# A change to a kernel

A Trainium2 kernel in raw Bass. Each change is traced through the code before it is run; then its result is given, and at the end why.

## The inputs

From the reference program:

~~~python
D_MODEL = 1024
BATCH = 1
SEQ = 512
DEPTH = 1
DEC_BATCH = 8
DEC_SEQ = 8
PAST_LEN = 1024
PAGE_SIZE = 128
N_HEADS = 16
N_KV_HEADS = 4
HEAD_DIM = D_MODEL // N_HEADS
GROUP = N_HEADS // N_KV_HEADS
WINDOW = 128
ATTN_BLOCK = WINDOW
D_ATTN = N_HEADS * HEAD_DIM
D_KV = N_KV_HEADS * HEAD_DIM
REC_HEADS = 8
REC_DK = 128
REC_DV = D_MODEL // REC_HEADS
D_REC_K = REC_HEADS * REC_DK
D_REC_V = REC_HEADS * REC_DV
REC_CHUNK = 64
D_FF = 4 * D_MODEL
N_MOD = 6
EPS = 1e-6
MASK_VALUE = -1e30
IN_SIZES = (D_ATTN, D_KV, D_KV, D_REC_K, D_REC_K, D_REC_V, D_REC_V, D_MODEL, D_MODEL)
IN_COLS = sum(IN_SIZES)
kernel_name = 'hybrid_swa_sink_alibi_hgrn2_adaln_step'
_drawn_inputs = setup_inputs
def setup_inputs(seed: int = 0) -> dict:
    key = jax.random.key(seed)
    ks = jax.random.split(key, 22)
    w_buf = min(WINDOW, PAST_LEN)
    def nrm(k, shape, scale):
        return jax.random.normal(k, shape, jnp.float32) * scale
    return {
        'x_prompt': nrm(ks[0], (BATCH, SEQ, D_MODEL), 1.0),
        'x_sample': nrm(ks[1], (DEC_BATCH, DEC_SEQ, D_MODEL), 1.0),
        'cache_win_k': nrm(ks[2], (DEPTH, DEC_BATCH, w_buf, N_KV_HEADS, HEAD_DIM), 1.0),
        'cache_win_v': nrm(ks[3], (DEPTH, DEC_BATCH, w_buf, N_KV_HEADS, HEAD_DIM), 1.0),
        'state_hgrn': nrm(ks[4], (DEPTH, DEC_BATCH, REC_HEADS, REC_DK, REC_DV), 0.3),
        'c_prompt': nrm(ks[5], (BATCH, D_MODEL), 1.0),
        'c_sample': nrm(ks[6], (DEC_BATCH, D_MODEL), 1.0),
        'norm_mix': 1.0 + nrm(ks[7], (DEPTH, D_MODEL), 0.02),
        'norm_mlp': 1.0 + nrm(ks[8], (DEPTH, D_MODEL), 0.02),
        'w_ada': nrm(ks[9], (DEPTH, D_MODEL, N_MOD * D_MODEL), 0.5 * D_MODEL ** -0.5),
        'b_ada': nrm(ks[10], (DEPTH, N_MOD * D_MODEL), 0.02),
        'w_in': nrm(ks[11], (DEPTH, D_MODEL, IN_COLS), D_MODEL ** -0.5),
        'attn_sinks': nrm(ks[12], (DEPTH, N_HEADS), 0.5),
        'hgrn_lb_logits': nrm(ks[13], (DEPTH, D_REC_K), 0.5),
        'hgrn_norm': 1.0 + nrm(ks[14], (DEPTH, D_REC_V), 0.02),
        'w_out': nrm(ks[15], (DEPTH, D_MODEL, D_MODEL), D_MODEL ** -0.5),
        'w_up': nrm(ks[16], (DEPTH, D_MODEL, D_FF), D_MODEL ** -0.5),
        'w_down': nrm(ks[17], (DEPTH, D_FF, D_MODEL), D_FF ** -0.5),
        'final_norm': 1.0 + nrm(ks[18], (D_MODEL,), 0.02),
    }
def setup_inputs(seed=0):
    import zlib
    import numpy as np
    out = dict(_drawn_inputs(seed))
    spreads = {}
    factors = {'state_hgrn': 8.0,
     'norm_mix': 2.82,
     'norm_mlp': 6.358,
     'attn_sinks': 29.853,
     'hgrn_norm': 8.0,
     'final_norm': 8.563}
    for name, (base, spread) in spreads.items():
        noise = np.random.default_rng([zlib.crc32(name.encode()), seed]).standard_normal(out[name].shape)
        drawn = base * np.exp(spread * noise) if base else spread * noise
        out[name] = __import__('jax').numpy.asarray(drawn.astype(out[name].dtype))
    for name, factor in factors.items():
        out[name] = (out[name] * factor).astype(out[name].dtype)
    return out
~~~

## The kernel

This version passes the check below. Parts that the changes do not touch are left out, as marked.

~~~python
import concourse.bass as bass
from concourse import mybir
from contextlib import ExitStack
F32 = mybir.dt.float32
F32R = mybir.dt.float32r
U8 = mybir.dt.uint8
ALU = mybir.AluOpType
ACT = mybir.ActivationFunctionType
AX = mybir.AxisListType
P = 128
DM = 1024
KT = DM // P
SEQ = 512
NB, NT = 8, 8
SMP = NB * NT
TOK = SEQ + SMP
HALF = TOK // 2
TT = SEQ // P
HEADS, KV, HD = 16, 4, 64
GRP = HEADS // KV
WIN = 128
# ... lines 22 to 24 left out
UC = 256
UW = KT * UC
NSEQ = 1 + NB
SEG = dict(q=0, k=1024, v=1280, rq=1536, rf=2560, ri=3584, rg=4608, ga=5632, gr=6656)
LEVELS = (64, 32, 16, 8, 4, 2, 1)
NL = len(LEVELS)
QSCALE = 0.5 * P ** -0.5
LEAST = 1e-19
VN = dict(mix=0, mlp=8, hgrn=16, fin=24, lb=32, bada=40)
NVEC = 88
def units():
    w_in = [("k", 0), ("v", 0)] + [("q", i) for i in range(4)]
    for p in (0, 1):
        w_in += [("rf", p), ("rq", p), ("ri", p)]
    w_in += [("ga", i) for i in range(4)]
    for p in (2, 3):
        w_in += [("rf", p), ("rq", p), ("ri", p)]
    for p in range(4):
        w_in += [("gr", p), ("rg", p)]
    out = [("ada", i) for p in range(4) for i in (p, p + 4)]
    rest = [("ada", i) for i in range(8, 20)]
# ... lines 46 to 50 left out
    out += [("ada", i) for i in range(20, 24)]
# ... lines 52 to 55 left out
UNITS = units()
NTILES = dict(ada=1, v=5, ri=5, dn=4)
READER = dict(ada="dve", k="act", v="act", q="act", rf="act", ri="act", ga="act", gr="act", up="act",
              rq="tanh", rg="tanh", out="dve", dn="dve")
CHUNKS = dict(ada=1, v=2, ri=2, dn=2)
SUMMED = 4
CG = 32
# ... lines 63 to 69 stand in the diff
JOINT = (("k", 0), ("up", 0))
class Tile:
    def __init__(self, t, u, kind, i, n, split):
        self.t, self.u, self.kind, self.i, self.n, self.split = t, u, kind, i, n, split
        self.pair = t % 2 + (2 if u < FRONT else 0)
def tiles():
    out, split = [], 0
    for u, (kind, i) in enumerate(UNITS):
        for n in range(NTILES.get(kind, 2)):
            out.append(Tile(len(out), u, kind, i, n, split))
        split += kind != "ada"
    return out
TILES = tiles()
SPLITS = [u for u, (kind, _) in enumerate(UNITS) if kind != "ada"]
LAST = {u: max(x.t for x in TILES if x.u == u) for u in range(len(UNITS))}
TANH = [x.t for x in TILES if x.kind in ("rq", "ga", "gr", "rg")]
def count_read(t, reader):
    if reader == "tanh":
        return TANH.index(t) + 1
# ... lines 89 to 94 left out
def attention_slots():
    for s in range(PREP, STEPS + 3):
        ev = []
# ... lines 98 to 102 left out
            ev += [("a_probs", s - 1), ("a_take", s - 1)]
        if s < STEPS:
            ev = [("a_score", s)] + ev + [("a_max", s), ("a_exp", s)]
# ... lines 106 to 148 stand in the diff
    first = {}
    for x in TILES:
        first.setdefault((x.kind, x.i), x.t)
    work = [[prep_slots(), first["q", 0], first["rf", 0]],
            [attention_slots(), first["rf", 0], first["ga", 0]],
            [hgrn_slots(0), first["ga", 0], first["rf", 2]],
            [hgrn_slots(1), first["ga", 0], first["rf", 3]],
            [hgrn_slots(2), first["rf", 3], first["gr", 0]],
            [hgrn_slots(3), first["gr", 0], first["gr", 2]]]
# ... lines 158 to 165 left out
    k_tile = TILES[first["k", 0]]
    for p in range(FRONT // 2):
# ... lines 168 to 173 left out
            yield ("ada_sum", x)
            yield ("evac", x)
        if p == 0:
# ... lines 177 to 182 stand in the diff
            yield ("mm", k_tile, p - 1)
    pending = None
    for x in TILES[FRONT:]:
# ... lines 186 to 189 left out
        if pending and joint:
            yield ("ada_sum", pending)
            yield ("evac", pending)
            pending = None
        if x.kind == "ada" and x.i == 20:
            n = SPLITS.index(UNITS.index(("up", 1)))
            yield ("hi", n)
            for q in range(4):
                yield ("lo", n, q)
            yield ("load", AFTER[SPLITS[n]])
        if x.kind == "ada" and x.i == 21:
# ... lines 201 to 203 left out
                yield ("modulate", 1, k)
        if x.kind == "q" and x.n == 0 and x.i == 1:
            yield ("tables",)
# ... lines 207 to 213 stand in the diff
            if x.kind == "rq" and x.n == 0 and c == 0:
                yield ("scan", x.i)
            at = x.n * CHUNKS.get(x.kind, 4) + c
            if at < 4 and (x.kind, x.i) != ("up", 0) and x.kind != "ada" and x.split + 1 < len(SPLITS):
                if at == 0:
                    yield ("hi", x.split + 1)
                yield ("lo", x.split + 1, at)
                if at == 3 and SPLITS[x.split + 1] in AFTER:
                    yield ("load", AFTER[SPLITS[x.split + 1]])
            yield from slot(x.t)
        if x.kind == "ada":
            yield ("ada_part", x)
# ... lines 226 to 233 stand in the diff
            yield ("masks",)
        if x.kind == "out":
            yield ("stats", 1, 2 * x.i + x.n)
# ... lines 237 to 240 left out
def program(nc, a, o):
    w_in, w_ada = a["w_in"][0], a["w_ada"][0]
    spill = nc.dram_tensor("residual", [P, KT * TOK], F32).ap()
    ctx = ExitStack()
    with ctx:
        def sb(name, shape, dt=F32, stack=ctx):
            return stack.enter_context(nc.sbuf_tensor(name, shape, dt))
        def sem(name):
            return ctx.enter_context(nc.semaphore(name))
        ident = sb("ident", [P, P])
        ones = sb("ones", [P, P])
        levels = sb("levels", [P, NL, HALF], U8)
        resets = sb("resets", [P, TOK], U8)
        own_seq = sb("own_seq", [SMP, NB])
        vec = sb("vec", [P, NVEC])
# ... lines 256 to 258 left out
        part = [sb(f"part{i}", [P, UC]) for i in range(2)]
# ... lines 260 to 262 left out
        lb = sb("lb", [P, KT])
# ... lines 264 to 270 left out
        raw = [sb(f"raw{i}", [P, UW]) for i in range(2)]
        wR = [sb(f"wR{i}", [P, 2, UW], F32R) for i in range(2)]
        xT = sb("xT", [P, KT, TOK])
        attnT = xT
        def stage(*tensors):
            st, out = ExitStack(), []
            for name, shape in tensors:
                out.append(sb(name, shape, F32, st))
            st.close()
            return out
        ZS = [2 * TOK, 2 * TOK, 2 * TOK, 5 * UC]
        (xn, cn, cgate, vrow, *ada) = stage(
# ... lines 283 to 296 stand in the diff
            g_names += [(f"b{s}", [P, 2, TOK]), (f"kr{s}", [P, 2, TOK]), (f"qs{s}", [P, 2, TOK]), (f"rv{s}", [P, TT + 1, UC])]
        (b0, kr0, qs0, rv0, b1, kr1, qs1, rv1, orec, D0, D1, D2, qt0, qt1, kt0, kt1, att, kh, eb, qh, khT, S, S0, S1, vblk) = stage(
            *g_names, ("orec", [P, KT, TOK]), ("D0", [P, TOK]), ("D1", [P, TOK]), ("D2", [P, TOK]), ("qt0", [P, HALF]), ("qt1", [P, HALF]),
# ... lines 300 to 306 left out
        (_, *late, xhat1) = stage(("gap3", [P, KT * 2 * TOK]), *[(f"late{i}", [P, UW]) for i in range(len(LATE))], ("xhat1", [P, KT, TOK]))
        xhat = [xhat0, xhat1]
        (_, ysb) = stage(("gap2", [P, KT * 2 * TOK]), ("ysb", [P, TT + 1, DM]))
        PS = ctx.enter_context(nc.psum_tensor("PS", [P, 8, 512], F32))
        A = [PS[:, 4 + i, :] for i in range(4)]
# ... lines 312 to 314 left out
        s_raw = [sem(f"s_raw{i}") for i in range(2)]
# ... lines 316 to 321 left out
        s_mm = sem("s_mm")
        s_act_free = sem("s_act_free")
        s_dve_free = sem("s_dve_free")
# ... lines 325 to 330 stand in the diff
        s_xe = sem("s_xe")
        s_hs = sem("s_hs")
        s_xr, s_mod, s_hhi, s_hlo = sem("s_xr"), sem("s_mod"), sem("s_hhi"), sem("s_hlo")
# ... lines 334 to 342 left out
        s_D, s_E, s_Qt, s_Kt, s_lv, s_pred = (sem(n) for n in ("s_D", "s_E", "s_Qt", "s_Kt", "s_lv", "s_pred"))
# ... lines 344 to 347 left out
        s_dss, s_sn = sem("s_dss"), sem("s_sn")
# ... lines 349 to 352 left out
        s_dve, s_act, s_pool = sem("s_dve"), sem("s_act"), sem("s_pool")
        def ordered(eng, own, start=None):
            seen = dict(start or {})
            def done(ins, s=None, by=1):
                s = own if s is None else s
                seen[s] = seen.get(s, 0) + by
                ins.then_inc(s, by)
                eng.wait_ge(s, seen[s])
            return done
        def pair_of(x):
            return PS[:, 2 * x.pair:2 * x.pair + 2, 0:HALF]
# ... lines 364 to 371 left out
        def weights(x, part, k, c0, cols=P):
            w = wR[split_index(x.split)]
            width = 512 if x.kind == "dn" else UC
# ... lines 375 to 380 left out
        def raw_loads(u):
            return sum(64 if UNITS[v][0] == "q" else 16 for v in RING if v <= u and SLOT[v] == SLOT[u])
        def prompt_step(s):
            hp, n = divmod(s - SAMP, TT)
# ... lines 385 to 388 left out
        def _(sp):
            sp.dma_start(cn[:], a["c"]).then_inc(s_const, 16)
            sp.dma_start(vrow[:], a["vectors"]).then_inc(s_const, 16)
            sp.dma_start(ident[:], a["k_ident"]).then_inc(s_const, 16)
# ... lines 393 to 402 stand in the diff
                    d = raw[SLOT[u]][:].rearrange("p (k j g c) -> p k j g c", j=2, g=2, c=HD)
                    for j in range(2):
                        for g in range(2):
                            h = (2 * (i // 2) + g) * GRP + 2 * (i % 2) + j
                            sp.dma_start(d[:, :, j, g, :], w_in[:, h * HD:(h + 1) * HD].rearrange("(k p) c -> p k c", p=P)).then_inc(s, 16)
                    return
                if kind == "dn":
# ... lines 410 to 417 stand in the diff
                    src = a["w_up"][0][:, i * UC:(i + 1) * UC]
                else:
                    at = SEG[kind] + i * UC
                    src = w_in[:, at:at + UC]
                sp.dma_start(dst, src.rearrange("(k p) c -> p k c", p=P)).then_inc(s, 16)
            def front_loads():
# ... lines 424 to 426 left out
                for u in range(FRONT):
                    at = UNITS[u][1] * UC
# ... lines 429 to 435 stand in the diff
                sp.dma_start(Kc[:], a["cache_win_k"][0].rearrange("b w h d -> w b (h d)")).then_inc(s_cache, 16)
                sp.dma_start(Vc[:], a["cache_win_v"][0].rearrange("b w h d -> w b (h d)")).then_inc(s_cache, 16)
            def table_loads():
                sp.dma_start(biasS[:], a["k_bias_s"]).then_inc(s_tables, 16)
                sp.dma_start(sink_s[:], a["sink_rows"]).then_inc(s_tables, 16)
                sp.dma_start(dist[:].rearrange("p a b -> p (a b)"), a["k_dist"]).then_inc(s_tables, 16)
# ... lines 442 to 445 left out
                sp.dma_start(resets_f[:], a["k_resets"]).then_inc(s_tables, 16)
                sp.dma_start(levels_f[:], a["k_levels"]).then_inc(s_tables, 16)
# ... lines 448 to 455 stand in the diff
                    cache_loads()
                elif ev == "tables":
                    table_loads()
                elif ev == "win":
# ... lines 460 to 463 left out
                    sp.dma_start(o["win_v_prompt"][0][0].rearrange("w h d -> w (h d)"), V[:, TT - 1, :]).then_inc(s_win, 16)
                    for b in range(NB):
                        rows = slice(b * NT, (b + 1) * NT)
                        sp.dma_start(o["win_k_sample"][0][b, WIN - NT:WIN].rearrange("w h d -> w (h d)"), probs[1][rows, 0:KV * HD]).then_inc(s_win, 16)
                        sp.dma_start(o["win_v_sample"][0][b, WIN - NT:WIN].rearrange("w h d -> w (h d)"), V[rows, TT, :]).then_inc(s_win, 16)
                elif ev == "g_start":
                    r = x[0]
# ... lines 471 to 476 stand in the diff
                    sp.dma_start(S0[:], a["state_hgrn"][0][:, r].rearrange("b k v -> k b v")).then_inc(s_s0, 16)
                elif ev == "g_norm":
                    r = x[0]
                    sp.wait_ge(s_sn, 2 * (r + 1))
# ... lines 481 to 483 left out
                elif ev == "evac" and x[0].kind == "rg" and x[0].t == LAST[x[0].u] and x[0].i == 3:
# ... lines 485 to 489 left out
                    for i, u in enumerate(LATE):
                        at = UNITS[u][1] * UC
                        sp.dma_start(late[i][:].rearrange("p (k c) -> p k c", c=UC),
                                     w_ada[:, at:at + UC].rearrange("(k p) c -> p k c", p=P)).then_inc(s_late[i], 16)
                elif ev == "final":
                    for n in range(KT // 2):
                        sp.wait_ge(s_yc, 4 * (n + 1))
                        lo, hi = n * 2 * P, (n + 1) * 2 * P
                        sp.dma_start(o["y_prompt"][0].rearrange("(i p) d -> p i d", p=P)[:, :, lo:hi], ysb[:, 0:TT, lo:hi]).then_inc(s_store, 16)
                        sp.dma_start(o["y_sample"].rearrange("b t d -> (b t) d")[:, lo:hi], ysb[0:SMP, TT, lo:hi]).then_inc(s_store, 16)
# ... lines 500 to 503 left out
        def _(pe):
            state = {"stat": 0}
            def front():
                pe.wait_ge(s_const, 3 * 16)
                pe.transpose(PS[:, 0, 0:NVEC], vrow[:, :], ident[0:NVEC, 0:NVEC]).then_inc(s_pe_front, 1)
                pe.wait_ge(s_dve_front, 1)
# ... lines 510 to 513 left out
                pe.wait_ge(s_dve_front, 3)
# ... lines 515 to 525 left out
            def stats(n):
                pe.wait_ge(s_acc, (n + 1) * SUMMED)
                for k, src in [(0, rb)] + [(k, square(k)) for k in range(SUMMED + 1, KT)]:
                    if k:
                        pe.wait_ge(s_sq, n * KT + k + 1)
                    for h in range(2):
                        mm = pe.matmul(PS[:, stats_bank(n) + h, 0:HALF], ones[:], src[:, h * HALF:(h + 1) * HALF], start=(k == 0), stop=(k == KT - 1))
                mm.then_inc(s_stat, 1)
            def tile_part(x, c):
                b0_, b1_ = 2 * x.pair, 2 * x.pair + 1
                if c == 0:
                    if x.t >= 2 and x.u != FRONT:
                        y = TILES[x.t - 2]
                        reader = READER[y.kind]
                        pe.wait_ge(dict(act=s_act_free, dve=s_dve_free, tanh=s_tused)[reader], count_read(y.t, reader))
                    if x.kind == "ada" and x.u < FRONT:
                        pe.wait_ge(s_ada[x.u], 16)
# ... lines 543 to 553 stand in the diff
                    mm.then_inc(s_mm, 1)
                    return
                if x.kind in ("v", "ri"):
                    for k in range(4 * c, 4 * c + 4):
                        lhs = [hR[:, part, k * TOK + x.n * P:k * TOK + (x.n + 1) * P] for part in range(2)]
                        for n, (l, w) in enumerate(((0, 0), (0, 1), (1, 0))):
                            mm = pe.matmul(PS[:, b0_, 0:UC], lhs[l], weights(x, w, k, 0, UC),
                                           start=(k == 0 and n == 0), stop=(k == KT - 1 and n == 2))
                    if c == 1:
                        mm.then_inc(s_mm, 1)
                    return
                if (x.kind, x.i) in JOINT:
                    if x.n:
                        return
                    if c == 0 and x.u != FRONT:
                        y = TILES[x.t - 1]
                        pe.wait_ge(dict(act=s_act_free, dve=s_dve_free, tanh=s_tused)[READER[y.kind]], count_read(y.t, READER[y.kind]))
                    for k in (2 * c, 2 * c + 1):
                        pe.wait_ge(s_hlo, (KT if x.kind == "up" else 0) + k + 1)
                        for m in range(2):
                            for h in range(2):
                                for n, (w, r) in enumerate(((0, 0), (0, 1), (1, 0))):
                                    rhs = hR[:, r, k * TOK + h * HALF:k * TOK + (h + 1) * HALF]
                                    mm = pe.matmul(PS[:, 2 * ((x.pair + m) % 2) + h, 0:HALF], weights(x, w, k, m * P), rhs,
                                                   start=(k == 0 and n == 0), stop=(k == KT - 1 and n == 2))
                    if c == 3:
                        mm.then_inc(s_mm, 2)
# ... lines 581 to 586 left out
                for k in ks:
# ... lines 588 to 598 left out
                    for n, (w, r) in enumerate(((0, 0), (0, 1), (1, 0))):
                        mm = pe.matmul(PS[:, 2 * x.pair + h, 0:HALF], weights(x, w, k, col), rhs[r],
                                       start=(k == 0 and n == 0), stop=(k == last and n == 2))
                if c == CHUNKS.get(x.kind, 4) - 1:
                    mm.then_inc(s_mm, 1)
            def ada_sum(x):
                n = ADA.index(x.u)
                pe.wait_ge(s_part, n + 1)
                for m in range(2):
                    mm = pe.matmul(PS[:, 2 * x.pair + 1, m * NSEQ:(m + 1) * NSEQ], part[n % 2][:, m * P:(m + 1) * P], collect[:], start=True, stop=True)
                mm.then_inc(s_asum, 1)
            def a_score(s):
                if s >= 1:
                    pe.wait_ge(s_max, s)
                if s < PREP:
                    if s == 0:
                        pe.wait_ge(s_cache, 2 * 16)
                        pe.wait_ge(s_dve_free, FRONT)
# ... lines 617 to 683 left out
            def g_diag(r):
                k, q = KR[r // 2 % 2], QS[r // 2 % 2]
                pe.wait_ge(s_tused, TANH.index(LAST[UNITS.index(("rq", r // 2))]) + 1)
                pe.wait_ge(s_otc, STEPS - PREP)
                if r:
                    pe.wait_ge(s_sn, 2 * r)
# ... lines 690 to 722 left out
            def g_sample(r, h):
# ... lines 724 to 729 left out
            def g_out(r):
                v, e = RV[r // 2 % 2], (r % 2) * P
                pe.wait_ge(s_pred, (r + 1) * NL)
# ... lines 733 to 759 left out
            for ev, *x in walk():
# ... lines 761 to 788 left out
                elif ev == "g_sample":
                    g_sample(*x)
# ... lines 791 to 798 left out
        def _(act):
            done = ordered(act, s_act)
            seen = {"tanh": 0}
# ... lines 802 to 812 stand in the diff
                if n:
                    act.wait_ge(s_x2, (n - 1) * KT + k + 1)
                if k == KT - 1:
                    act.preload_act_table(ACT.Ln)
                done(act.activation(square(k)[:], xT[:, k, :], ACT.Square), s_sq)
            def rms(bank, size, signal):
                for h in range(2):
                    done(act.activation(rb[:, h * HALF:(h + 1) * HALF], PS[:, bank + h, 0:HALF], ACT.Ln, scale=1.0 / size, bias=eps[:, 0:1]))
                done(act.activation(rb[:], rb[:], ACT.Exp, scale=-0.5), signal)
# ... lines 822 to 840 left out
            def evac(x):
                src = pair_of(x)
                if READER[x.kind] == "dve":
                    return
                act.wait_ge(s_mm, x.t + 1)
                if x.kind in ("k", "q"):
                    dst = kT[:, x.n, :] if x.kind == "k" else qT[:, 2 * x.i + x.n, :]
                    done(act.activation(halves(dst), src, ACT.Copy), s_act_free)
                elif x.kind in ("v", "ri"):
                    rows = P if x.n < TT else SMP
                    dst = V if x.kind == "v" else RV[x.i % 2]
                    done(act.activation(dst[0:rows, x.n, :], PS[0:rows, 2 * x.pair, 0:UC], ACT.Copy), s_act_free)
                elif x.kind == "rf":
# ... lines 854 to 858 left out
                    done(act.activation(halves(tmp[x.n][:]), src, ACT.Sigmoid), s_act_free)
                    if x.n == 1:
                        for e in range(2):
                            r = 2 * x.i + e
                            act.wait_ge(s_clamp, r + 1)
                            done(act.activation(tmp[e][:], tmp[e][:], ACT.Ln, scale=omlb[:, r:r + 1], bias=lb[:, r:r + 1]), s_ln)
                elif x.kind in ("rq", "ga", "gr", "rg"):
# ... lines 866 to 870 left out
                    done(act.activation(halves(tmp[2 + n % 2][:]), src, ACT.Tanh, scale=0.5), s)
                elif x.kind == "up":
# ... lines 873 to 876 left out
                    done(act.activation(halves(t), src, ACT.Relu), s_act_free)
                    done(act.activation(t, t, ACT.Square), s_sq2)
            def a_exp(s):
# ... lines 880 to 882 left out
                if s < SAMP:
                    done(act.activation(p[:, 0:P + SMP], p[:, 0:P + SMP], ACT.Exp, bias=m[:, 1, 0:1], accum_out=m[:, 3, 0:1]))
                    done(act.activation(m[:, 2, 0:1], m[:, 2, 0:1], ACT.Exp), s_exp)
                    return
                k0 = prompt_step(s)[3][0] * P
                for e in range(2):
                    t = p[:, e * 2 * P + k0:(e + 1) * 2 * P]
                    done(act.activation(t, t, ACT.Exp, bias=m[:, 1, e:e + 1], accum_out=m[:, 3, e:e + 1]))
                done(act.activation(m[:, 2, :], m[:, 2, :], ACT.Exp), s_exp)
            def a_take(s):
# ... lines 893 to 895 left out
                if s < SAMP:
                    done(act.activation(probsT[:, 0:P], A[1][:, 0:P], ACT.Copy))
                    done(act.activation(probsT[0:SMP, P:2 * P], A[1][0:SMP, P:2 * P], ACT.Copy), s_ptc)
                    return
                k0 = prompt_step(s)[3][0] * 2 * P
                done(act.activation(probsT[:, k0:4 * P], A[1][:, k0:4 * P], ACT.Copy), s_ptc)
            def a_put(s):
# ... lines 903 to 905 left out
                if s < SAMP:
                    b = s - PREP
                    src = A[3][0:HD, 0:P].rearrange("p (k e t) -> p k e t", e=2, t=NT)
                    cols = slice(SEQ + b * NT, SEQ + (b + 1) * NT)
                    done(act.activation(attnT[0:HD, :, cols], src[:, :, 0, :], ACT.Copy))
                    done(act.activation(attnT[HD:P, :, cols], src[:, :, 1, :], ACT.Copy), s_otc)
# ... lines 912 to 914 left out
            def g_exp(r, l):
                m, i = LEVELS[l], r * NL + l
                n = TOK if m < NT else SEQ
                act.wait_ge(s_D, i + 1)
                d = D[i % 3][:, 0:n].rearrange("p (a m) -> p a m", m=2 * m)
# ... lines 920 to 925 stand in the diff
            def g_keys(r):
                act.wait_ge(s_kt, r + 1)
# ... lines 928 to 940 left out
            for ev, *x in walk():
# ... lines 942 to 961 left out
                elif ev == "g_exp":
                    g_exp(*x)
                elif ev == "g_hats":
                    g_hats(*x)
# ... lines 966 to 972 left out
        def _(dve):
# ... lines 974 to 979 left out
            def front():
# ... lines 981 to 984 left out
                dve.wait_ge(s_act_front, 1)
                done(dve.scalar_tensor_tensor(cn[:], cgate[:], 1.0, cn[:], ALU.add, ALU.mult))
                done(dve.tensor_scalar(cn[:], cn[:], 0.5, None, ALU.mult), s_dve_front)
                dve.wait_ge(s_pe_front, 1)
# ... lines 989 to 1001 stand in the diff
                done(dve.tensor_tensor(lb[:], omlb[:], omlb[:], ALU.subtract))
                done(dve.tensor_scalar(omlb[:], lb[:], -1.0, 1.0, ALU.mult, ALU.add))
# ... lines 1004 to 1007 left out
            def masks():
                dve.wait_ge(s_tables, 7 * 16)
                done(dve.tensor_copy(resets[:], resets_f[:]))
                done(dve.tensor_copy(levels[:].rearrange("p a b -> p (a b)"), levels_f[:]))
            def ada_part(x):
                n = ADA.index(x.u)
                if n >= 2:
                    dve.wait_ge(s_asum, n - 1)
                dve.wait_ge(s_mm, x.t + 1)
                done(dve.tensor_copy(part[n % 2][:], PS[:, 2 * x.pair, 0:UC]), s_part)
            def scale_vectors(n, k0):
                sc, g = (KT, VN["mix"]) if n == 0 else (4 * KT, VN["mlp"])
                v = mods[:, sc + k0:sc + k0 + 2, :]
                done(dve.scalar_tensor_tensor(v, v, 1.0, vec[:, g + k0:g + k0 + 2].unsqueeze(2).to_broadcast([P, 2, NSEQ]), ALU.add, ALU.mult), s_vec)
            def modulate(n, k0):
# ... lines 1023 to 1028 left out
                if k0 == 0:
                    dve.wait_ge(s_rb, n + 1)
                    if n:
                        dve.wait_ge(s_state_out, 32 * RH)
                        dve.wait_ge(s_mm, max(x.t for x in TILES if x.kind == "rg") + 1)
# ... lines 1034 to 1042 left out
            def hi(n):
                u = SPLITS[n]
                dve.wait_ge(s_raw[SLOT[u]], raw_loads(u))
                if n >= 2:
                    dve.wait_ge(s_mm, LAST[SPLITS[n - 2]] + 1)
                done(dve.tensor_copy(wR[split_index(n)][:, 0, :], raw[SLOT[u]][:]), s_hi)
            def lo(n):
                w = wR[split_index(n)]
                done(dve.tensor_tensor(w[:, 1, :], raw[SLOT[SPLITS[n]]][:], w[:, 0, :].bitcast(F32), ALU.subtract), s_lo, 4)
            def residual(x, m, gate):
                b0_ = 2 * x.pair
                dve.wait_ge(s_mm, x.t + 1)
# ... lines 1055 to 1061 left out
            def evac(x):
                if x.kind == "ada":
                    m = 2 * x.i
                    dve.wait_ge(s_asum, ADA.index(x.u) + 1)
# ... lines 1066 to 1095 left out
                elif x.kind == "up":
                    n = 2 * x.i + x.n
                    if n == 0:
                        dve.wait_ge(s_mm, max(y.t for y in TILES if y.kind == "out") + 1)
                    if n >= 8:
                        dve.wait_ge(s_mm, LAST[UNITS.index(("dn", 2 * (n // 4 - 2) + 1))] + 1)
# ... lines 1102 to 1113 left out
            def q_blocks(i):
                if i == 0:
                    done(dve.memset(Qblk[:].rearrange("p a b c -> p (a b c)"), 0.0))
                dve.wait_ge(s_act_free, count_read(LAST[UNITS.index(("q", i))], "act"))
                for g in (i // 2 * 2, i // 2 * 2 + 1):
                    rows, T = slice((g % 2) * HD, (g % 2 + 1) * HD), g // 2
                    for j in (i % 2 * 2, i % 2 * 2 + 1):
                        c = g * GRP * NT + j * NT
                        src = per_seq(qT[rows, T * GRP + j, SEQ:TOK])
                        done(dve.tensor_copy(Qblk[rows, T, :, c:c + NT], src), s_qb)
            def a_max(s):
# ... lines 1125 to 1145 left out
                for e in range(2):
                    cols = slice(e * 2 * P + k0, (e + 1) * 2 * P)
                    h = 2 * hp + e
                    done(dve.tensor_tensor_reduce(p[:, cols], A[0][:, cols], biasP[:, e, k0:2 * P], HD ** -0.5, sink[:, h:h + 1],
                                                  ALU.add, ALU.max, m[:, 0, e:e + 1]), s_max if e else None)
                done(dve.tensor_tensor(m[:, 2, :], sink[:, 2 * hp:2 * hp + 2], m[:, 0, :], ALU.subtract))
                done(dve.tensor_scalar(m[:, 1, :], m[:, 0, :], -1.0, None, ALU.mult), s_neg)
            def a_scale(s):
# ... lines 1154 to 1161 left out
                if s < SAMP:
                    for g in range(KV):
                        rows = slice(g * GRP * NT, (g + 1) * GRP * NT)
                        done(dve.tensor_scalar(osb[rows, 0:HD], A[2][rows, g * HD:(g + 1) * HD], m[rows, 4, 0:1], None, ALU.mult),
                             s_o if g == KV - 1 else None)
                    return
                done(dve.tensor_tensor(osb[:].rearrange("p (e d) -> p e d", e=2), A[2][:, 0:P].rearrange("p (e d) -> p e d", e=2),
# ... lines 1169 to 1174 left out
            def g_operands(r, l):
                m, n = LEVELS[l], r * NL + l
# ... lines 1177 to 1198 left out
            def g_level(r, l):
                m, n = LEVELS[l], r * NL + l
                w = TOK if m < NT else SEQ
# ... lines 1202 to 1208 stand in the diff
                    dve.wait_ge(s_out, r)
                else:
                    dve.wait_ge(s_win, (2 + 2 * NB) * 16)
                    dve.wait_ge(s_otc, STEPS - PREP)
                done(dve.tensor_tensor(qh[:], QS[s][:, r % 2, :], eb[:], ALU.mult), s_qh)
                done(dve.tensor_tensor(kh[:], KR[s][:, r % 2, :], kh[:], ALU.mult), s_kh)
# ... lines 1215 to 1229 left out
            def g_sample(r, h):
                dve.wait_ge(s_dss, 2 * r + h + 1)
                for b in range(4 * h, 4 * h + 4):
# ... lines 1233 to 1235 left out
                    done(dve.scalar_tensor_tensor(S1[:, b, :], S0[:, b, :], last, A[3 - h][:, (b % 4) * P:(b % 4 + 1) * P], ALU.mult, ALU.add),
                         s_sn if b % 4 == 3 else None)
            def g_scale(r):
                dve.wait_ge(s_rbo, r + 1)
                done(dve.scalar_tensor_tensor(orec[:, r, :], osc[:], vec[:, VN["hgrn"] + r:VN["hgrn"] + r + 1], rb[:], ALU.mult, ALU.mult), s_or)
            def final():
                dve.wait_ge(s_rb, 3)
                for k in range(KT):
                    if k >= 4:
                        dve.wait_ge(s_yt, k - 3)
                    done(dve.scalar_tensor_tensor(tmp[k % 4][:], xT[:, k, :], vec[:, VN["fin"] + k:VN["fin"] + k + 1], rb[:], ALU.mult, ALU.mult), s_y)
            for ev, *x in walk():
# ... lines 1248 to 1253 left out
                elif ev == "lo" and x[0] < 2 and x[1] == 0:
                    lo(x[0])
# ... lines 1256 to 1274 left out
                elif ev == "g_operands":
                    g_operands(*x)
                elif ev == "g_diag":
# ... lines 1278 to 1285 stand in the diff
                    g_state(*x)
                elif ev == "g_sample":
                    g_sample(*x)
                elif ev == "g_scale":
                    g_scale(*x)
# ... lines 1291 to 1293 left out
        def _(pool):
            done = ordered(pool, s_pool, {s_lo: 8})
            def lo(n, q):
# ... lines 1297 to 1300 left out
                cols = slice(q * UW // 4, (q + 1) * UW // 4)
                done(pool.tensor_tensor(w[:, 1, cols], raw[SLOT[SPLITS[n]]][:, cols], w[:, 0, cols].bitcast(F32), ALU.subtract), s_lo)
# ... lines 1303 to 1306 left out
            def modulate(n, k0):
                for k in (k0, k0 + 1):
                    pool.wait_ge(s_hhi, n * KT + k + 1)
                    cols = slice(k * TOK, (k + 1) * TOK)
                    done(pool.tensor_tensor(hR[:, 1, cols], tmp[k % 4][:], hR[:, 0, cols].bitcast(F32), ALU.subtract), s_hlo)
            def g_diff(r, l):
                m, n = LEVELS[l], r * NL + l
# ... lines 1314 to 1321 left out
                done(pool.tensor_tensor(D[n % 3][:, 0:w].rearrange("p (a m) -> p a m", m=2 * m), bv,
                                        bv[:, :, m - 1:m].to_broadcast([P, w // (2 * m), 2 * m]), ALU.subtract), s_D)
            def g_hats(r):
                if r:
                    pool.wait_ge(s_or, r)
                for lo, hi, m, last in ((0, SEQ, P, False), (SEQ, TOK, NT, True)):
                    bv = B[r // 2 % 2][:, r % 2, lo:hi].rearrange("p (a m) -> p a m", m=m)
                    done(pool.tensor_tensor(kh[:, lo:hi].rearrange("p (a m) -> p a m", m=m), bv[:, :, m - 1:m].to_broadcast([P, (hi - lo) // m, m]),
                                            bv, ALU.subtract), s_dx if last else None)
            def evac(x):
                if x.kind == "up":
# ... lines 1333 to 1335 left out
                    done(pool.tensor_tensor(a_[:, 1, :], tmp[n % 2][:], a_[:, 0, :].bitcast(F32), ALU.subtract), s_alo)
            for ev, *x in walk():
                if ev == "lo":
                    lo(*x)
# ... lines 1340 to 1352 left out
def constants():
# ... lines 1354 to 1357 left out
    dist = np.stack([d, np.where((d >= 0) & (d <= WIN), 0.0, far)], 1).astype(np.float32)
# ... lines 1359 to 1405 left out
~~~

## The check

Each version is built for the chip and then run in the instruction-level simulator with its race detector on. The run must end, and the outputs must be finite and agree with the reference within bounds. A version can fail by a data race, a semaphore race, a deadlock, NaN or inf, wrong values, a read of memory that it has not written, or a refusal by the build. The simulator fills memory that was never written with NaN and refuses most reads of bytes that still belong to an earlier tile. The race detector takes semaphore waits and drains, with what follows from them, as order. Queue order serves between TensorE's matmuls and transposes, except in the row-tile case below; on another engine it does not order a compute instruction's write after an earlier compute instruction's read, whatever the distance. It also counts as data races, when nothing orders them, two engines on one PSUM bank and 32-partition quadrant, reads included; two matmuls from different row tiles of one tiling mode into one bank and quadrant; and two Pool instructions in which different Q7 cores both read or both write the same 16 partitions, the cores being counted from each operand's start partition. A wait on an engine's compute instruction covers its earlier compute instructions. Most reads of SBUF or PSUM bytes last written under another tensor's name are refused, padding included.

## Change 1, to the kernel above

~~~diff
--- before.py
+++ after.py
@@ -63,7 +63,8 @@
 FRONT = 8
 ADA = [u for u, x in enumerate(UNITS) if x[0] == "ada"]
 LATE = [u for u, x in enumerate(UNITS) if x[0] == "ada" and x[1] >= 20]
-RING = [u for u in range(FRONT, len(UNITS)) if u not in LATE]
+MID = [u for u in ADA if u >= FRONT and u not in LATE]
+RING = [u for u in range(FRONT, len(UNITS)) if u not in ADA]
 SLOT = {u: n % 2 for n, u in enumerate(RING)}
 BEFORE = {u: RING[n - 2] for n, u in enumerate(RING) if n >= 2}
 AFTER = {u: RING[n + 2] for n, u in enumerate(RING) if n + 2 < len(RING)}
@@ -106,43 +107,48 @@
         yield ev
     yield [("win", 0)]
 def hgrn_slots(pair):
-    def begin(r):
-        return [("g_start", r), ("g_diff", r, 0), ("g_diff", r, 1), ("g_exp", r, 0), ("g_diff", r, 2), ("g_operands", r, 0), ("g_exp", r, 1)]
-    yield begin(2 * pair)
+    first, second = 2 * pair, 2 * pair + 1
+    def at(n):
+        return divmod(n, NL)[0] + first, n % NL
+    yield [("g_start", first), ("g_diff", first, 0), ("g_diff", first, 1), ("g_exp", first, 0), ("g_diff", first, 2),
+           ("g_operands", first, 0), ("g_exp", first, 1)]
     yield []
     yield []
-    for r in (2 * pair, 2 * pair + 1):
+    for r in (first, second):
+        if r == second:
+            yield []
         for k in range(NL + 2):
             ev = []
-            if k == 0 and r % 2:
-                yield []
             if k == 0:
                 ev += [("g_diag", r)]
             if k < NL:
-                if k + 1 < NL:
-                    ev += [("g_operands", r, k + 1)]
+                n = (r - first) * NL + k
+                if n + 1 < 2 * NL:
+                    ev += [("g_operands", *at(n + 1))]
                 ev += [("g_level", r, k)]
-                if k == 0 and r % 2:
-                    ev += [("g_scale", r - 1)]
-                if k + 2 < NL:
-                    ev += [("g_exp", r, k + 2)]
-                if k + 3 < NL:
-                    ev += [("g_diff", r, k + 3)]
+                if n + 2 < 2 * NL:
+                    ev += [("g_exp", *at(n + 2))]
+                if n + 3 < 2 * NL:
+                    ev += [("g_diff", *at(n + 3))]
+            if k == 0 and r == second:
+                ev += [("g_scale", first)]
             if k == 1:
                 ev += [("g_hats", r)]
             if k == 2:
+                ev += [("g_products", r)]
+            if k == 3:
                 ev += [("g_keys", r)]
-            if k == 3:
+            if k == 4:
                 ev += [("g_state", r)]
-            if k in (4, 5):
-                ev += [("g_sample", r, k - 4)]
+            if k in (5, 6):
+                ev += [("g_sample", r, k - 5)]
             if k == NL:
                 ev += [("g_out", r)]
-                if r % 2 == 0:
-                    ev += begin(r + 1)
+                if r == first:
+                    ev += [("g_start", second)]
             if k == NL + 1:
                 ev += [("g_norm", r)]
-                if r % 2:
+                if r == second:
                     ev += [("g_scale", r)]
             yield ev
 def walk():
@@ -177,6 +183,7 @@
             yield ("hi", 0)
             yield ("lo", 0, 0)
             yield ("load", AFTER[SPLITS[0]])
+            yield ("load_mid", MID[0])
             yield ("caches",)
         yield ("modulate", 0, 2 * p)
         if p:
@@ -207,7 +214,7 @@
         for c in range(CHUNKS.get(x.kind, 4)):
             if x is not k_tile or c == 3:
                 yield ("mm", x, c)
-            if pending and c == 0:
+            if pending and c == (0 if x.kind == "ada" else 2 if x.kind != "v" and x.kind != "ri" else 1):
                 yield ("ada_sum", pending)
                 yield ("evac", pending)
                 pending = None
@@ -226,8 +233,8 @@
             pending = x
         else:
             yield ("evac", x)
-        if x.kind == "ada" and x.u in AFTER:
-            yield ("load", AFTER[x.u])
+        if x.u in MID[:-1]:
+            yield ("load_mid", MID[MID.index(x.u) + 1])
         if x.kind == "q" and x.n == 1:
             yield ("q_blocks", x.i)
         if x.kind == "q" and x.n == 1 and x.i == 2:
@@ -283,14 +290,14 @@
             ("xn", [P, TT + 1, DM]), ("cn", [NSEQ, DM]), ("cgate", [NSEQ, DM]), ("vrow", [NVEC, P]),
             *[(f"ada{i}", [P, UW]) for i in range(FRONT)])
         (xhat0,) = stage(("xhat0", [P, KT, TOK]))
-        (Kc, levels_f, resets_f, _, KcT, Qblk, _, Vc, biasP, dist, pr0, pr1, probsT, qT, kT, V, biasS, osb) = stage(
+        (Kc, levels_f, resets_f, _, KcT, Qblk, _, Vc, biasP, dist, pr0, pr1, probsT, qT, kT, V, biasS, osb, mid) = stage(
             ("Kc", [P, NB, KV * HD]), ("levels_f", [P, NL * HALF]), ("resets_f", [P, TOK]),
             ("gap0", [P, sum(ZS) - NB * KV * HD - NL * HALF - TOK]),
             ("KcT", [P, NB, 2, P]), ("Qblk", [P, 2, NB, P]), ("gap1", [P, sum(ZS) - 4 * NB * P]),
             ("Vc", [P, NB, KV * HD]), ("biasP", [P, 2, 2 * P]), ("dist", [P, 2, 2 * P]),
             ("pr0", [P, 512]), ("pr1", [P, 512]), ("probsT", [P, 512]),
             ("qT", [P, KT, TOK]), ("kT", [P, 2, TOK]), ("V", [P, TT + 1, KV * HD]), ("biasS", [P, P + 120]),
-            ("osb", [P, P]))
+            ("osb", [P, P]), ("mid", [P, UW]))
         probs = [pr0, pr1]
         g_names = []
         for s in range(2):
@@ -325,6 +332,7 @@
         s_hi, s_lo = sem("s_hi"), sem("s_lo")
         s_pe_front, s_act_front, s_dve_front = sem("s_pe_front"), sem("s_act_front"), sem("s_dve_front")
         s_ada = [sem(f"s_ada{i}") for i in range(FRONT)]
+        s_mid = sem("s_mid")
         s_late = [sem(f"s_late{i}") for i in range(len(LATE))]
         s_sq, s_acc, s_stat, s_rb = sem("s_sq"), sem("s_acc"), sem("s_stat"), sem("s_rb")
         s_part, s_asum = sem("s_part"), sem("s_asum")
@@ -393,10 +401,7 @@
             def load(u):
                 kind, i = UNITS[u]
                 if u in BEFORE:
-                    if UNITS[BEFORE[u]][0] == "ada":
-                        sp.wait_ge(s_mm, LAST[BEFORE[u]] + 1)
-                    else:
-                        sp.wait_ge(s_lo, 4 * (SPLITS.index(BEFORE[u]) + 1))
+                    sp.wait_ge(s_lo, 4 * (SPLITS.index(BEFORE[u]) + 1))
                 s = s_raw[SLOT[u]]
                 dst = raw[SLOT[u]][:].rearrange("p (k c) -> p k c", c=UC)
                 if kind == "q":
@@ -410,8 +415,6 @@
                     g, half = divmod(i, 2)
                     src = a["w_down"][0][g * 512:(g + 1) * 512, half * 512:(half + 1) * 512]
                     dst = raw[SLOT[u]][:].rearrange("p (k c) -> p k c", c=512)
-                elif kind == "ada":
-                    src = w_ada[:, i * UC:(i + 1) * UC]
                 elif kind == "out":
                     src = a["w_out"][0][:, i * UC:(i + 1) * UC]
                 elif kind == "up":
@@ -429,7 +432,13 @@
                     sp.dma_start(ada[u][:].rearrange("p (k c) -> p k c", c=UC),
                                  w_ada[:, at:at + UC].rearrange("(k p) c -> p k c", p=P)).then_inc(s_ada[u], 16)
                     if u == 1:
-                        load(FRONT)
+                        load(RING[0])
+                load(RING[1])
+            def load_mid(u):
+                n = MID.index(u)
+                sp.wait_ge(s_mm, LAST[MID[n - 1]] + 1 if n else FRONT)
+                at = UNITS[u][1] * UC
+                sp.dma_start(mid[:].rearrange("p (k c) -> p k c", c=UC), w_ada[:, at:at + UC].rearrange("(k p) c -> p k c", p=P)).then_inc(s_mid, 16)
             def cache_loads():
                 sp.wait_ge(s_mm, FRONT)
                 sp.wait_ge(s_hhi, KT)
@@ -448,8 +457,8 @@
             for ev, *x in walk():
                 if ev == "load":
                     load(x[0])
-                    if x[0] == AFTER[FRONT]:
-                        load(FRONT + 1)
+                elif ev == "load_mid":
+                    load_mid(x[0])
                 elif ev == "front":
                     front_loads()
                 elif ev == "caches":
@@ -471,6 +480,7 @@
                     if r == 0:
                         sp.wait_ge(s_win, (2 + 2 * NB) * 16)
                         sp.wait_ge(s_otc, STEPS - PREP)
+                        sp.wait_ge(s_mm, LAST[MID[-1]] + 1)
                     else:
                         sp.wait_ge(s_out, r)
                         sp.wait_ge(s_sn, 2 * r)
@@ -543,11 +553,11 @@
                     elif x.u in LATE:
                         pe.wait_ge(s_late[LATE.index(x.u)], 16)
                     elif x.kind == "ada":
-                        pe.wait_ge(s_raw[SLOT[x.u]], raw_loads(x.u))
+                        pe.wait_ge(s_mid, 16 * (MID.index(x.u) + 1))
                     elif x.n == 0:
                         pe.wait_ge(s_lo, 4 * (x.split + 1))
                 if x.kind == "ada":
-                    w = ada[x.u] if x.u < FRONT else late[LATE.index(x.u)] if x.u in LATE else raw[SLOT[x.u]]
+                    w = ada[x.u] if x.u < FRONT else late[LATE.index(x.u)] if x.u in LATE else mid
                     for k in range(KT):
                         rows = slice(k % 4 * CG, (k % 4 + 1) * CG)
                         mm = pe.matmul(PS[rows, b0_, 0:UC], cT[:, k, :], w[:, k * UC:(k + 1) * UC], start=(k < 4), stop=(k >= 4))
@@ -802,11 +812,11 @@
             def front():
                 act.wait_ge(s_const, 3 * 16)
                 done(act.activation(cgate[:], cn[:], ACT.Tanh, scale=0.5), s_act_front)
+                act.wait_ge(s_dve_front, 4)
+                done(act.activation(lb[:], lb[:], ACT.Exp), s_act_front)
                 for k in range(KT):
                     act.wait_ge(s_xe, k + 2)
                     squares(0, k)
-                act.wait_ge(s_dve_front, 4)
-                done(act.activation(lb[:], lb[:], ACT.Exp), s_act_front)
             def squares(n, k):
                 if k > SUMMED:
                     act.wait_ge(s_acc, n * SUMMED + k - 4)
@@ -920,6 +930,8 @@
                 done(act.activation(d[:, :, m:2 * m], d[:, :, m:2 * m], ACT.Exp))
                 done(act.activation(d[:, :, 0:m], d[:, :, 0:m], ACT.Exp, scale=-1.0), s_E)
             def g_hats(r):
+                if r:
+                    act.wait_ge(s_sn, 2 * r)
                 done(act.activation(eb[:], B[r // 2 % 2][:, r % 2, :], ACT.Exp))
                 act.wait_ge(s_dx, r + 1)
                 done(act.activation(kh[:], kh[:], ACT.Exp), s_ex)
@@ -989,13 +1001,13 @@
                 done(dve.tensor_copy(vec[:], PS[:, 0, 0:NVEC]), s_dve_front)
                 dve.wait_ge(s_pe_front, 2)
                 done(dve.tensor_copy(cT[:, :, 0:NSEQ], PS[:, 1, 0:KT * NSEQ].rearrange("p (k c) -> p k c", c=NSEQ)), s_dve_front)
+                lo = vec[:, VN["lb"]:VN["lb"] + KT]
+                done(dve.tensor_tensor(lb[:], lo, lo, ALU.subtract), s_dve_front)
                 dve.wait_ge(s_pe_front, 3)
                 done(dve.tensor_copy(xT[:, :, SEQ:TOK], PS[:, 2, :].rearrange("p (k t) -> p k t", t=SMP)), s_xe)
                 for k in range(KT):
                     dve.wait_ge(s_pe_front, 4 + k)
                     done(dve.tensor_copy(xT[:, k, 0:SEQ], PS[:, (3 + k) % 8, :]), s_xe)
-                lo = vec[:, VN["lb"]:VN["lb"] + KT]
-                done(dve.tensor_tensor(lb[:], lo, lo, ALU.subtract), s_dve_front)
                 dve.wait_ge(s_act_front, 2)
                 done(dve.reciprocal(omlb[:], lb[:]))
                 done(dve.tensor_tensor(omlb[:], lb[:], omlb[:], ALU.mult))
@@ -1202,7 +1214,7 @@
                 dve.wait_ge(s_lv, n + 1)
                 half = lambda t: t[:, 0:w // 2].rearrange("p (a m) -> p a m", m=m)
                 done(dve.copy_predicated(att[:, 0:w].rearrange("p (a m) -> p a m", m=2 * m)[:, :, m:2 * m], half(levels[:, l, :]), half(A[l % 2])), s_pred)
-            def g_hats(r):
+            def g_products(r):
                 dve.wait_ge(s_ex, r + 1)
                 s = r // 2 % 2
                 if r:
@@ -1278,8 +1290,8 @@
                     g_diag(*x)
                 elif ev == "g_level":
                     g_level(*x)
-                elif ev == "g_hats":
-                    g_hats(*x)
+                elif ev == "g_products":
+                    g_products(*x)
                 elif ev == "g_keys":
                     g_keys(*x)
                 elif ev == "g_state":
~~~

### Trace

**Step 1. The hunks.**
- `MID` (ada 8..19, 12 units) leaves `RING`, which now equals the split units.
- `hgrn_slots`: level work (`D`, `qt`, `kt`, banks A[0], A[1]) runs on from the first head into the second. Keys, state and samples move one slot later. `g_products` is split off.
- `walk`: `load_mid` is yielded, and the pending `ada_sum`/`evac` move to chunk 2, 1 or 0.
- Stage: `mid` [P, 2048] follows `osb`. New semaphore `s_mid`.
- SP: `load` loses its ada arm, `load(RING[1])` moves forward, `load_mid` is added, and the S0 load gains a wait.
- PE: ada reads `mid` after `s_mid`.
- ACT/DVE front: the `lb` work moves earlier. ACT `g_hats` gains a wait on `s_sn`.

**Step 2. Where is `mid`, and who owned its bytes?**
In 4-byte words, sum(ZS) is 3·1152+1280 = 4736. Kc, levels_f, resets_f and gap0 end at 4736; KcT, Qblk and gap1 at 9472. Vc ends at 11520, biasP 12032, dist 12544, pr0/pr1/probsT 14080, qT 18688, kT 19840, V 21120, biasS 21368, osb 21496. So `mid` is 21496..23544.
The front stage is 5120+1024+1024+128 = 7296, plus 8·2048 = 23680. `mid` lies inside its reach, over the end of ada6 and over ada7. No growth there.
The first load waits `s_mm` ≥ FRONT = 8, which is the completion of front tiles 0..7. TensorE matmuls complete in program order, as the Trainium skill's TensorE page states, so all ada6/ada7 reads are over. The DMA writes all 2048 columns under the name `mid` before PE reads them.

**Step 3. Reuse of the single `mid` buffer.**
Trip 0: wait 8, load, `s_mid` 16, PE waits 16·1. Trip 1: SP waits `LAST[MID[0]] + 1`, then loads to 32. Trip 11: waits for MID[10], loads to 192, and PE waits 192. `x.u in MID[:-1]` gives loads for 1..11, once each. Load n+1 starts only after the matmuls that waited for load n, so two DMAs never share the semaphore in flight. The DMA page's warning about a shared semaphore does not bite.

**Step 4. The raw ring.**
Does every ring unit still get loaded? RING[0] and RING[1] load in the front and neither is in `BEFORE`. `("load", AFTER[SPLITS[0]])` loads RING[2]; during split s, `lo(s+1)` at chunk 3 loads RING[s+3]. The first `up` unit is skipped by the chunk rule, and the ada 20 branch does that work for `("up", 1)`. Each load waits `s_lo` ≥ 4·(index of BEFORE + 1), whose `lo` was just yielded. `raw_loads` counts over the same RING. This closes.

**Step 5. The delayed `ada_sum`.**
An ada tile uses pair t%2; the next tile has the other pair. Tile t+2 waits `s_dve_free` through `y = TILES[x.t - 2]`, and the walk puts `evac(pending)` inside tile t+1. Chunk 2 exists for four-chunk kinds, 1 for v/ri, 0 for ada; a joint tile flushes first. `dn` has two chunks and would miss chunk 2, but `up` lies between late ada and dn. `part[n % 2]` keeps its wait `s_asum` ≥ n-1. No bank is rewritten early.

**Step 6. Front counters.**
DVE raises `s_dve_front` for cn (1), vec (2), cT (3), lb (4): same numbers as before. ACT waits 4 and raises `s_act_front` to 2; DVE waits 2 only after the xT copies. The lb write needs only vec, which `done` has already waited for. ACT's squares still wait on `s_xe`. No cycle.

**Step 7. `mid` against the recurrent stage.**
The g stage begins with 2·4736 + 4608 = 14080, then D0..D2 to 15808, qt0/qt1 to 16384; later shapes are left out, but S0, S1 or vblk may cover words from 21496. The S0 load waits `s_mm` ≥ LAST[MID[-1]]+1. S1 is written by DVE after `s_dss`, and DVE has itself waited `s_mm` for each MID tile in `ada_part`, if those precede it in the walk. vblk's writer is left out.
Could the new SP wait deadlock? Only if `g_start` 0 came before MID[-1] in the walk. `g_start` 0 comes at the first `ga` tile; the interleaving of `rest` is in left-out lines. Twelve w_in units stand before ga0 and there are twelve middle ada units, so one each fits. The printed lines show no cycle.

**Step 8. Level stream across heads.**
Slot n yields operands(n+1), level(n), exp(n+2), diff(n+3). At n=4 diff is (second,0), at n=6 operands is (second,0). `D[n % 3]`: diff(7) reuses D[1] after operands(4), yielded in slot 3. NL = 7 is odd, so (first,6) and (second,0) both use A[0] through `A[l % 2]`. Does PE overwrite A[0] before DVE reads it? `g_diag(1)` precedes level (second,0) and waits `s_sn` ≥ 2; DVE does `g_sample(first,1)` after `g_level(first,6)` in slot 6, so that count implies the read is over. The choice and guard of the qt/kt buffers in `g_operands` are left out.

**Step 9. att, eb, kh, qh.**
att: `g_level(second,0)` still follows `g_out(first)`, with `g_diag` between. eb: ACT rewrites it after `act.wait_ge(s_sn, 2 * r)`, which covers DVE's earlier product and sample reads. kh: Pool waits `s_or` ≥ r, raised by `g_scale(first)` in the second head's slot 0, and that needs `g_norm`. qh: `g_products` keeps `dve.wait_ge(s_out, r)`. `g_products` in slot 2 follows the hats in slot 1 and precedes `g_keys` in slot 3.

**Step 10. What the later sample loses.**
Earlier `g_sample(r,1)` ran in slot 5, ahead of `g_level(r,6)`, so `s_pred` ≥ 7(r+1) implied that A[2] and A[3] were evacuated. Now sample 1 follows level 6 on DVE. `g_out` waits `s_pred` ≥ 7(r+1), which no longer covers the read of A[2]. If `g_out` or `g_norm` writes A[2] without another wait, that is a bank conflict. Their banks and further waits are left out. A[0] and A[1] are covered by `s_pred`. This stays an open risk, not a shown fault.

**Step 11. Weighing.**
Every printed buffer reuse closes. The riskiest new access is the DMA into `mid`, closed by `sp.wait_ge(s_mm, LAST[MID[n - 1]] + 1 if n else FRONT)`; eb's new wait covers the tightened stream. Should it fail, a race around A[2] or qt comes first, then a deadlock at the S0 wait. The forecast is a pass.

Verdict before the run: it passes the check (chance of passing: 62 in 100).

### Result

The version passed the check.

## Why change 1 passed

A near version failed with a data race:

~~~text
RaceCondition: Single-core race (core 0)
WRITE(eb) without proper synchronization with prior op READ(eb) which is DVE instruction #594, but this WRITE is only synchronized with DVE instructions through #593.
Prior Instruction I-12282 : DVE TensorScalarPtr wait:S[s_dss]>=2 out=[dt.float32@S1_set+512:[[1024, 128], [1, 128]]] in=[dt.float32@S0_set+512:[[1024, 128], [1, 128]], dt.float32@eb_set+551:[[576, 128], [1, 1]], dt.float32@PS_set+3072:[[4096, 128], [1, 128]]] op0=AluOpType.mult reverse0=False op1=AluOpType.add reverse1=False apply_transpose=False is_tensor_scalar_addr=False is_scalar_tensor_tensor=True is_tensor_tensor_scan=False negate_second_output=False  update:S[s_dve]++1
[cut]
~~~

From that version to this one:

~~~diff
--- before.py
+++ after.py
@@ -931,4 +931,6 @@
                 done(act.activation(d[:, :, 0:m], d[:, :, 0:m], ACT.Exp, scale=-1.0), s_E)
             def g_hats(r):
+                if r:
+                    act.wait_ge(s_sn, 2 * r)
                 done(act.activation(eb[:], B[r // 2 % 2][:, r % 2, :], ACT.Exp))
                 act.wait_ge(s_dx, r + 1)
~~~

The risky place is `eb`. ACT's `g_hats` rewrites it for head r, while DVE's `g_sample` of head r-1 takes a column of it as the scalar `last`. The added lines `if r:` / `act.wait_ge(s_sn, 2 * r)` keep this right: `g_sample` raises `s_sn` at `b % 4 == 3`, twice a head, so 2r comes only after the last sample read of the previous head.

The near version lacks those lines, and its message shows the unprotected read. It waits `S[s_dss]>=2`, which is r=0, h=1. S1 and S0 stand at 512 = 4·128, so b=4, and `eb_set+551` is 512+4·8+7. ACT's write is ordered only through DVE #593; the read is #594.

Before the change, `g_sample(r, 1)` ran in slot 5, ahead of `g_level(r, 6)`. An ACT wait that followed from `s_pred` at 7(r+1) therefore covered the read. Now sample 1 follows level 6, so #593 is likely that level's `copy_predicated`; ACT's link to it is in lines left out.

The deciding rule comes from the check: only semaphore waits and drains, with what follows from them, order two engines. The skill agrees that engines synchronize only through semaphores.

On a chip. No chip run of this version is shown, and a pass in the simulator leaves that open.

The trace in hindsight. The forecast was right. Step 9 decided it: it named `eb` and closed it with `act.wait_ge(s_sn, 2 * r)`, the exact lines the near version lacks. Step 10 found the underlying shift, sample 1 moving behind level 6, but listed only PSUM banks as losing cover; the near run shows `eb` lost it too.

The word offsets, the `s_mid` counts and the slot numbers recount as written.

The run settles, for the simulator, step 10's doubt about A[2], step 8's about qt/kt, and step 7's about the S0 wait and vblk. Steps 7, 8 and 10 rested partly on left-out lines; "one each fits" in step 7 was a guess.

To carry over. When a software pipeline moves a consumer behind the instruction whose semaphore other engines wait on, list every buffer that consumer reads, scalar operands included, and find for each next writer a wait that still covers the moved read.
